# A change to a kernel

A Trainium2 kernel in raw Bass for eight cores. Each change is traced through the code before it is run; then its result is given, and at the end why.

## The inputs

From the reference program:

~~~python
D_MODEL = 2048
BATCH = 2
SEQ = 8192
DEPTH = 1
HEAD_DIM = 128
BLOCK = 128
EPS = 1e-6
DIL_PATTERNS = ((128, 1), (512, 4), (2048, 16))
N_GROUPS = len(DIL_PATTERNS)
A_HEADS_PER_GROUP = 8
A_HEADS = N_GROUPS * A_HEADS_PER_GROUP
A_WIDTH = A_HEADS * HEAD_DIM
A_OUT = A_HEADS_PER_GROUP * HEAD_DIM
B_Q_HEADS = 16
B_KV_HEADS = 2
B_GROUP = B_Q_HEADS // B_KV_HEADS
B_WINDOW = 128
B_Q_WIDTH = B_Q_HEADS * HEAD_DIM
B_KV_WIDTH = B_KV_HEADS * HEAD_DIM
D_FF = 4 * D_MODEL
N_ATTN_HEADS = B_Q_HEADS + A_HEADS
OFF_QA = 0
OFF_KA = OFF_QA + A_WIDTH
OFF_VA = OFF_KA + A_WIDTH
OFF_QB = OFF_VA + A_WIDTH
OFF_KB = OFF_QB + B_Q_WIDTH
OFF_VB = OFF_KB + B_KV_WIDTH
OFF_GA = OFF_VB + B_KV_WIDTH
OFF_GB = OFF_GA + D_MODEL
IN_COLS = OFF_GB + D_MODEL
kernel_name = "hybrid_dilated_swa_sink_gated_block"
def setup_inputs(seed: int = 0) -> dict:
    key = jax.random.key(seed)
    ks = jax.random.split(key, 15)
    f32 = jnp.float32
    def w(k, shape, fan_in):
        return jax.random.normal(k, shape, f32) * (fan_in ** -0.5)
    def gain(k, shape):
        return 1.0 + 0.1 * jax.random.normal(k, shape, f32)
    return {
        "x": jax.random.normal(ks[0], (BATCH, SEQ, D_MODEL), f32),
        "norm1_g": gain(ks[1], (DEPTH, D_MODEL)),
        "w_in": w(ks[2], (DEPTH, D_MODEL, IN_COLS), D_MODEL),
        "q_norm_a": gain(ks[3], (DEPTH, HEAD_DIM)),
        "k_norm_a": gain(ks[4], (DEPTH, HEAD_DIM)),
        "q_norm_b": gain(ks[5], (DEPTH, HEAD_DIM)),
        "k_norm_b": gain(ks[6], (DEPTH, HEAD_DIM)),
        "sinks_b": 0.5 * jax.random.normal(ks[7], (DEPTH, B_Q_HEADS), f32),
        "w_branch_a": w(ks[8], (DEPTH, A_OUT, D_MODEL), A_OUT),
        "w_branch_b": w(ks[9], (DEPTH, B_Q_WIDTH, D_MODEL), B_Q_WIDTH),
        "w_out": w(ks[10], (DEPTH, D_MODEL, D_MODEL), D_MODEL),
        "norm2_g": gain(ks[11], (DEPTH, D_MODEL)),
        "w_ff1": w(ks[12], (DEPTH, D_MODEL, D_FF), D_MODEL),
        "w_ff2": w(ks[13], (DEPTH, D_FF, D_MODEL), D_FF),
    }
~~~

## The kernel

This version passes the check below. Parts that the changes do not touch are left out, as marked.

~~~python
import math
from contextlib import ExitStack
from dataclasses import dataclass
import numpy as np
import ml_dtypes
import concourse.bass as bass
import concourse.mybir as mybir
from concourse.bass_utils import run_bass_kernel_spmd
F32 = mybir.dt.float32
BF16 = mybir.dt.bfloat16
AF = mybir.ActivationFunctionType
ALU = mybir.AluOpType
D = 2048
NCH = 16
TOWN = 2048
TEXT = 4096
DFF = 8192
EPS = 1e-6
NEG = -1.0e9
N_CORES = 8
OFF_QA, OFF_KA, OFF_VA, OFF_QB, OFF_KB, OFF_VB, OFF_GA, OFF_GB = 0, 3072, 6144, 9216, 11264, 11520, 11776, 13824
IN_COLS = 15872
class Grp:
    def __init__(self, name, d, halo, nheads):
        self.name, self.d, self.halo, self.nheads = name, d, halo, nheads
        self.start = TOWN - halo
        self.L = (halo + TOWN) // d
        self.Lq = TOWN // d
        self.nb = self.Lq // 128 + 1
        self.nblk = d * self.nb
        self.ktot = halo + TOWN
# ... lines 32 to 34 left out
GB = Grp("b", 1, 128, 2)
AGRPS = [GA0, GA1, GA2]
def alibi_slopes():
    i = np.arange(1, 41, dtype=np.float32)
    return (2.0 ** (-8.0 * i / 40)).astype(np.float32)
NPIECE = 124
NV = {"a0": 8, "a1": 8, "a2": 8, "b": 2}
STEPS, NG, TAIL, QLEAD = 160, 128, 20, 6
# ... lines 43 to 45 left out
    done = 0
# ... lines 47 to 50 left out
        done = want
# ... lines 52 to 56 left out
    for kind, i in jobs:
# ... lines 58 to 61 left out
    def __init__(self, nc, base, limit):
        self.nc, self.base, self.limit, self.n = nc, base, limit, 0
    def at(self, name, shape, dtype, off):
        nbytes = int(np.prod(shape[1:])) * (4 if dtype == F32 else 2)
        assert off % 32 == 0 and self.base + off + nbytes <= self.limit, (name, off, nbytes)
        self.n += 1
        return self.nc.alloc_sbuf_tensor_at(f"{name}_{self.n}", list(shape), dtype, offset=self.base + off)
def ap_of(t):
    return t if isinstance(t, bass.AP) else t[:]
def custom_ap(base_ap, extra_off, dims):
    a = ap_of(base_ap)
    return bass.AP(a.tensor, a.offset + extra_off, [list(a.ap[0])] + [list(x) for x in dims])
class Q:
    def __init__(self, eng):
        self.eng, self.seen = eng, {}
    def wait_ge(self, sem, value):
        if self.seen.get(sem.name, 0) < value:
            self.seen[sem.name] = value
            self.eng.wait_ge(sem, value)
# ... lines 81 to 103 left out
    def __init__(self, n, limits):
        self.free, self.usable, self.limits = list(range(n)), set(range(n)), limits
        self.of, self.use, self.next = {}, {}, 0
        self.total = [0] * 16
# ... lines 108 to 121 left out
NOST = 6
# ... lines 123 to 126 left out
        self.done = {}
# ... lines 128 to 143 left out
    def add(self, kind, **kw):
        it = Item(kind, **kw)
        self.order.append(it)
        return it
    def load(self, upto=NPIECE):
        for p in self.slots.fill(upto):
            s = self.slots.of[p]
            self.add("wload", i=p, stage=s, n=self.slots.use[p], mm=self.slot_done.get(s, ()))
    def release(self, pieces, mm):
        for p, ev in zip(pieces, mm):
            s = self.slots.of[p]
            self.slot_done[s] = ev
            self.slot_last[s] = len(self.order)
            if s in self.slots.usable:
                self.slots.free.append(s)
        self.load()
    def main_bank(self):
        b = self.main % self.ring
        self.main += 1
        return b
    def flush(self):
        while self.pending:
            it = self.pending.pop(0)
            if it.kind == "ep":
                lo, cnt = self.sum_ring
                b = lo + self.nsum % cnt
                self.nsum += 1
                it.sum_bank, it.sum_free = b, self.bank_free[b]
                self.bank_free[b] = ("f_ln", it.n)
            self.order.append(it)
# ... lines 174 to 188 left out
    def proj(self, piece, t0, n, dst, halo_copy=False, **kw):
        self.nf += 1
        b = self.main_bank()
        it = Item("proj", n=self.nf, pieces=(piece,), t0=t0, ncols=n, bank=b, bank_free=self.bank_free[b],
                  job=dst, halo_copy=halo_copy, **kw)
        self.order.append(it)
        self.flush()
        self.add("proj2", job=it)
        self.bank_free[b] = ("f_out", self.nf)
        self.pending.append(Item("ep", n=self.nf, job=it))
# ... lines 199 to 216 left out
    def put_out(self, it, idx):
        s = self.no % NOST
        self.no += 1
        it.stage, it.stage_use, it.pieces = s, self.o_uses[s], (idx,)
        self.o_uses[s] += 1
        self.o_stored[idx].append((s, 16 * self.o_uses[s]))
    def add_pv(self, st):
        g, h, _, is_b, slot, _ = UNITS[st // 4]
        it = self.add("pv", i=st // 4, j=st % 4, n=st)
        if is_b:
            self.put_out(it, slot)
        return [(h, c) for c in range(4)] if g is GA2 and st % 4 == 3 else []
    def add_fin(self, h, c):
        self.put_out(self.add("fin", i=h, j=c), h)
    def build(self):
        self.norm_stage()
        self.key_stage()
        self.attention_stage()
# ... lines 235 to 239 left out
        def va(sl, j):
            nonlocal vb
            self.values(GA2, j, tuple(4 * sl + i for i in range(4)), 512, 512 * sl, vb % 4)
            vb += 1
        def tr(j):
            for half in range(2):
                b = 4 + (2 * j + half) % 4
                self.add("tr", i=j, j=half, bank=b, bank_free=self.bank_free[b])
                self.bank_free[b] = ("x_tc1", j + 1) if half else ("x_tc0", j + 1)
# ... lines 249 to 287 left out
    def v_slab(self, g, pieces, ncols, col0):
        for blk in range(g.nblk):
            r, jb = divmod(blk, g.nb)
            t0 = g.start + g.d * 128 * jb + r
            self.flush()
            self.values(g, blk, pieces, ncols, col0, self.main_bank(), t0, t0 == TOWN - 128)
        self.v_stored[g.name] = list(self.stage_uses)
        self.release(pieces, [("v_mm", self.nv)] * len(pieces))
# ... lines 296 to 343 left out
        def job(kind, i):
            p = piece_of[kind, i // 4]
            if kind == "q":
                self.proj(p, TOWN + 512 * (i % 4), 512, ("q", UNITS[i // 4][0], i // 4, 512 * (i % 4)),
                          first=i % 4 == 0)
                ev = ("f_mm", self.nf)
            else:
                self.gate(i, p)
                ev = ("g_mm", self.ng)
            if last_of[kind, i // 4] == (kind, i):
                self.release((p,), [ev])
        self.add("prep", i=0)
        self.add("prep", i=1)
        for kind, i in plan:
# ... lines 358 to 398 left out
TSLOT = 12
B11, B21, B22, T1, T2, T3, T4 = range(7)
PRODUCT = {"P1": (0, "A11", B11, True), "P2": (0, "A12", B21, False), "P6": (1, "S2", T2, True),
           "P7": (1, "A21", T3, False), "P4": (1, "A22", T4, False), "P5": (2, "S1", T1, True),
           "P3": (2, "S4", B22, False)}
BRANCH = {"a11": (6, "Wa0", 0), "a12": (7, "Wa0", 1), "a21": (6, "Wa1", 0), "a22": (7, "Wa1", 1)}
QUARTER = {"11": (0, 0), "12": (0, 1), "21": (1, 0), "22": (1, 1)}
# ... lines 406 to 418 left out
class Tail:
    def __init__(self, plan):
        self.quads = []
        nd = ne = nu = na = ncb = 0
        for p in range(2):
            stages = [("D", 0), ("E", 0)] + [(k, s) for s in range(4) for k in "UY"]
            for kind, s in stages:
                src = 80 * p + 8 if kind == "U" else len(self.quads) - 8
                for n in range(8):
                    self.quads.append(Quad(len(self.quads), p, kind, n, s, nd, ne, nu, na, ncb, src))
                    nd += kind == "D"
                    ne += kind == "E"
                    nu += kind == "U"
                    na += kind in "EY"
                    ncb += kind in "DEU"
        self.prod, nprod, release = {}, 0, []
# ... lines 435 to 453 left out
        for q in self.quads:
            for name in self.blocks(q) + ["S1", "S2", "S4"]:
                if n < TSLOT:
                    k, ev = first[n], None
                else:
                    i, was, done = freed[n - TSLOT]
                    k, ev = self.slot[i, was], (done, 4 * i + 4)
                self.slot[q.i, name], self.slot_free[q.i, name] = k, ev
                if name[0] != "S":
# ... lines 463 to 465 left out
    def blocks(self, q):
        return ["A21", "A22", "A11", "A12"] + (["Wa0", "Wa1"] if q.kind == "D" else [])
    def products(self, q):
        names = [(q.i, "P1")]
        if q.i and self.quads[q.i - 1].kind != "D":
            names.append((q.i - 1, "P4"))
        if q.kind == "D":
            rest = ["P6", "P5", "a11", "a12", "P7", "P2", "a21", "a22", "P3", "P4"]
        else:
            rest = ["P6", "P5", "P2", "P7", "P3"] + (["P4"] if q.i == 159 else [])
        return names + [(q.i, x) for x in rest]
def area_of(n):
    return (n + 6) % 8
SLOPES = alibi_slopes()
UNITS = []
# ... lines 481 to 485 left out
NU = len(UNITS)
def attn_blocks(g, f):
    if g.d == 1:
        return [(128 * (4 * f + j), 4 * f + j, 4 * f + j + 1, 4 * f + j, 4 * f + j + 1) for j in range(4)]
    if g.d == 4:
        return [(512 * f + 128 * j, 5 * f + j, 5 * f + j + 1, 5 * f + j, 5 * f + j + 1) for j in range(4)]
    return [(128 * r, 2 * r, 2 * r + 1, r, 16 + r) for r in range(4 * f, 4 * f + 4)]
def count_steps(kind_of):
    seen, out = {}, []
    for st in range(STEPS):
        k = kind_of(st)
        seen[k] = seen.get(k, 0) + 1
        out.append((k, seen[k]))
    return out
def step_kind(st):
    g = UNITS[st // 4][0]
    return "b" if g is GB else "a0" if g is GA0 else "a12"
STEP_N = count_steps(step_kind)
OUT_FREE = {"b": "o_b", "a0": "o_a0", "a12": "o_add"}
SUM_FREE = {"b": "r_ln", "a0": "d_copy", "a12": "d_add"}
def build_program():
    nc = bass.Bass("TRN2", target_bir_lowering=False, dynamic_dma_scratch_size=4096)
    def dram(name, shape, dt, kind):
        return nc.dram_tensor(name, list(shape), dt, kind=kind).ap()
# ... lines 510 to 533 left out
    quads = tail.quads
    psum = [nc.alloc_psum_tensor(f"bank{i}", [128, 512], F32) for i in range(8)]
    CB = 4224
# ... lines 537 to 545 left out
    A = Area(nc, CB + 1216, 229344)
    W0, OWN, HAL = 0, 32768, 98304
    RX = HAL + 65536
    VST = RX + 32768
    G1 = VST + 4096
    RTAB = G1 + 8192
# ... lines 552 to 563 left out
    KEYB = {"a0": 4352, "a1": 5120, "a2": 8192, "b": 4352}
# ... lines 565 to 574 left out
    PT = [A.at(f"PT{i}", [128, 1024], BF16, off + 16384 + 2048 * i) for i in range(2)]
# ... lines 576 to 578 left out
    PS = [A.at(f"PS{i}", [128, 512], BF16, (W0 + 31744, off + 20480)[i]) for i in range(2)]
# ... lines 580 to 584 left out
    tw = [A.at(f"tw{i}", [128, 1024], BF16, W0 + 2048 * i) for i in range(TSLOT)]
    s1 = [A.at(f"s1{i}", [128, 512], F32, W0 + 24576 + 2048 * i) for i in range(2)]
    t16 = A.at("t16", [128, 512], F32, W0 + 28672)
    U = A.at("U", [128, 7, 8, 512], BF16, OWN)
    t15 = A.at("t15", [128, 512], F32, OWN + 57344)
    r2b = A.at("r2b", [128, 1024], F32, OWN + 59392)
    x12 = [A.at(f"x12{i}", [128, 512], BF16, OWN + 63488 + 1024 * i) for i in range(2)]
    H = A.at("H", [128, 7, 8, 512], BF16, HAL)
    ACC = HAL + 57344
    acc = [A.at(f"acc{i}", [128, 2, 1024], F32, ACC + 8192 * i) for i in range(8)]
    oA = [A.at(f"oA{p}", [128, 8, 1024], BF16, ACC + (0, 49152)[p]) for p in range(2)]
    gt = [[A.at(f"gt{p}{i}", [128, 2, 2, 1024], F32, ACC + (16384, 0)[p] + 16384 * i) for i in range(2)]
# ... lines 597 to 600 left out
    S = {}
    es = ExitStack()
    def sems(*names):
        for name in names:
            S[name] = es.enter_context(nc.semaphore(name))
    sems("c_id", "c_g1", "c_gvec", "c_sink", "c_g2", "c_rtab")
    for pre, n in (("x_in", 3), ("w_in", TSLOT), ("v_out", 8), ("k_out", 2), ("z_out", 6), ("o_out", NOST), ("o_in", 5),
                   ("gt_in", 2), ("xr_in", 8), ("y_out", 8)):
        sems(*[f"{pre}{i}" for i in range(n)])
    sems(*[f"kin_{g.name}" for g in AGRPS + [GB]], *[f"vin_{g.name}" for g in AGRPS + [GB]])
    sems("ones", "x_sq", "x_ln", "x_rstd", "x_norm", "x_tr", "x_tc0", "x_tc1", "hb", "gvs", "esx")
    sems("v_mm", "v_act", "v_dve", "f_mm", "f_sq", "f_sum", "f_ln", "f_rb", "f_out", "g_mm", "g_act", "g_dve")
    sems("e_c", "e_p", "s_mm", "p_exp", "p_t", "p_s", "pv_mm", "ps_mm", "r_ln", "r_rec", "o_b", "o_a0", "d_copy",
         "o_add", "d_add", "n_ln", "n_rec", "o_fin")
    sems("prod", "wsum", "snap", "t16", "t15", "comb", "ocomb")
    sems("sig", "m_ga", "m_c", "m_gb", "m_add")
    sems("acc_t", "acc11", "acc22", "acc12", "acc21", "h2", "sqe", "sqacc", "hl_hi", "hl_lo", "n2_sum", "n2_ln", "n2_exp")
    sems("uc", "u_relu", "u_act", "u12", "vmul", "rmul")
    def after(e, ev):
        if ev:
            e.wait_ge(S[ev[0]], ev[1])
    def weight(p):
        return w[plan.slots.of[p]]
    def weight_in(e, p):
        e.wait_ge(S[f"w_in{plan.slots.of[p]}"], 16 * plan.slots.use[p])
    def hsl(c, t0, n):
        return hH[:, c, t0:t0 + n] if t0 < TOWN else hO[:, c, t0 - TOWN:t0 - TOWN + n]
    def perm(tile, d, L, u0, n):
        if d == 1:
            return tile[:, u0:u0 + n]
        return custom_ap(tile, u0 // d, [[1, n // d], [L, d]])
    def step_free(st, names, bank):
        if st == 0:
            return plan.attn_free[bank]
        kind, n = STEP_N[st - 1]
        return names[kind], n
    def head_slots(e, idx, stored, sem):
        for s, v in stored[idx]:
            e.wait_ge(S[f"{sem}{s}"], v)
    nquad = len(quads)
    def prod_done(e, i, name):
        e.wait_ge(S["prod"], tail.prod[i, name])
    def slot_ready(e, q, name):
        ev = tail.slot_free[q.i, name]
        k = tail.slot[q.i, name]
        if ev:
            e.wait_ge(S["prod"], ev[0])
            e.wait_ge(S["wsum"], ev[1])
        else:
            after(e, plan.slot_done[k // 2])
            if k in plan.slot_done:
                after(e, plan.slot_done[k])
    def block_in(e, q, name):
        k = tail.slot[q.i, name]
        old = plan.slots.total[k] if k < len(w) else 0
        e.wait_ge(S[f"w_in{k}"], 16 * (old + tail.slot_use[q.i, name]))
    def wblock(q, name):
        return tw[tail.slot[q.i, name]]
    def weight_sum(e, eng, q, x):
        name, a, b, op = (("S1", "A21", "A22", ALU.add), ("S2", "S1", "A11", ALU.subtract),
                          ("A21", "A11", "A21", ALU.subtract), ("S4", "A12", "S2", ALU.subtract))[x]
        for src in (a, b):
            if src[0] == "A":
                block_in(e, q, src)
        e.wait_ge(S["wsum"], 4 * q.i + x)
        if name[0] == "S":
            slot_ready(e, q, name)
        eng.tensor_tensor(out=wblock(q, name)[:], in0=wblock(q, a)[:], in1=wblock(q, b)[:], op=op).then_inc(S["wsum"], 1)
    def head_comb(e, eng, p, x):
        if p:
            prod_done(e, quads[80 * p - 9].i, "P4")
        e.wait_ge(S["ocomb"], 4 * p + x)
        if x == 0:
# ... lines 674 to 684 left out
        eng.tensor_tensor(out=H[:, o, :, :], in0=H[:, a, :, :], in1=H[:, b, :, :],
                          op=ALU.subtract).then_inc(S["ocomb"], 1)
    def operand_in(e, q, op, c):
        if q.kind == "D":
# ... lines 689 to 692 left out
            return
        by = quads[q.src + c]
        if op in (T1, T2, T3, T4):
            e.wait_ge(S["comb"], 4 * by.kc + {T1: 1, T3: 2, T2: 3, T4: 4}[op])
# ... lines 697 to 702 left out
    def operand_free(e, q):
        if q.kind == "D" and q.p == 0:
            e.wait_ge(S["g_mm"], NG)
        else:
            prod_done(e, quads[q.i - q.n - 1].i, "P4")
    def nsqacc(q, x):
        return 30 * q.p + max(0, 4 * q.n + x + 1 - 2)
    def pe_program(eng):
# ... lines 711 to 811 left out
        def bank_ready(q, r):
            b = 3 * (q.i % 2) + r
            if q.i < 2:
                after(e, {4: ("p_exp", 2 * STEPS - 1), 5: ("p_exp", 2 * STEPS)}.get(b, plan.bank_free[b]))
                return
            o = quads[q.i - 2]
            if o.kind == "D":
                e.wait_ge(S[("m_gb", "m_c", "m_c")[r]], (4 * o.kd + 2, 3 * o.kd + 3, 3 * o.kd + 2)[r])
            elif o.kind == "U":
                e.wait_ge(S[("u_relu", "uc", "uc")[r]], 3 * o.ku + (1, 3, 2)[r])
            else:
                e.wait_ge(S[("acc11", "acc21", "acc12")[r]], o.ka + 1)
        def product(q, name):
            r, wname, op, first = PRODUCT[name]
            pb = psum[3 * (q.i % 2) + r]
            if wname in ("A11", "A12", "A22"):
                block_in(e, q, wname)
            else:
                e.wait_ge(S["wsum"], 4 * q.i + {"S1": 1, "S2": 2, "A21": 3, "S4": 4}[wname])
            if first:
                bank_ready(q, r)
            elif name == "P2":
                e.wait_ge(S["snap"], q.i + 1)
            elif name == "P7":
                e.wait_ge(S["t16"], q.i + 1)
            elif name == "P3":
                e.wait_ge(S["t15"], q.i + 1)
            elif q.kind == "D":
                e.wait_ge(S["m_c"], 3 * q.kd + 1)
            elif q.kind == "U":
                e.wait_ge(S["uc"], 3 * q.ku + 1)
            else:
                e.wait_ge(S["acc22"], q.ka + 1)
            src = U if q.kind in "EY" else H
            for c in range(8):
                operand_in(e, q, op, c)
                mm = eng.matmul(psum[3 * (q.i % 2) + r][:, :], lhsT=wblock(q, wname)[:, 128 * c:128 * c + 128],
                                rhs=src[:, op, c, :], start=first and c == 0, stop=c == 7,
                                skip_group_check=not first)
            mm.then_inc(S["prod"], 1)
# ... lines 852 to 880 left out
    def act_program(eng):
# ... lines 882 to 994 left out
        def snapshot(q):
            if q.i >= 2:
# ... lines 997 to 1001 left out
                else:
                    e.wait_ge(S["t16"], o.i + 1)
                    e.wait_ge(S["t15"], o.i + 1)
                    e.wait_ge(S["acc_t"], 3 * o.ka + 3)
            else:
                after(e, plan.slot_done[6])
            prod_done(e, q.i, "P1")
            eng.copy(out=s1[q.i % 2][:], in_=psum[3 * (q.i % 2)][:, :]).then_inc(S["snap"], 1)
        def sigmoids(kd):
            p, n = divmod(kd, 8)
            e.wait_ge(S[f"gt_in{kd % 2}"], 32 * (kd // 2 + 1))
            for j in range(2):
                g = gt[p][kd % 2][:, j, :, :]
                eng.activation(out=g, in_=g, func=AF.Sigmoid).then_inc(S["sig"], 1)
        def second_norm(q, x):
            o, t = QUARTER[x]
            y = ("11", "22", "12", "21").index(x)
            a = acc[area_of(q.n)][:, o, 512 * t:512 * t + 512]
            e.wait_ge(S["acc" + x], q.ka + 1)
            e.wait_ge(S["c_g2"], 16)
            if x == "12":
# ... lines 1023 to 1035 left out
            else:
# ... lines 1037 to 1040 left out
                elif q.p:
                    e.wait_ge(S["u_act"], 96)
                    e.wait_ge(S["vmul"], 32)
                else:
                    for z in range(NOST):
# ... lines 1046 to 1048 left out
        def up(q, x):
            y = ("11", "22", "21").index(x)
            operand_free(e, q)
            if x == "11":
                prod_done(e, q.i, "P2")
                src, dst = psum[3 * (q.i % 2)][:, :], rt[0][:]
                e.wait_ge(S["sqacc"], 30 * (q.p + 1))
                e.wait_ge(S["u_act"], 3 * q.ku)
            else:
                src = dst = t15[:] if x == "22" else s1[q.i % 2][:]
                e.wait_ge(S["uc"], 3 * q.ku + y + 1)
            if q.s == 0 and q.n in (4, 5):
                e.wait_ge(S["n2_sum"], 2 * q.p + 2)
            eng.activation(out=dst, in_=src, func=AF.Relu).then_inc(S["u_relu"], 1)
            e.wait_ge(S["u_relu"], 3 * q.ku + y + 1)
            eng.activation(out=U[:, (B11, B22, B21)[y], q.n, :], in_=dst, func=AF.Square).then_inc(S["u_act"], 1)
        def norm_factors(p):
            for t in range(2):
                r = r2b[:, 512 * t:512 * t + 512]
                e.wait_ge(S["n2_sum"], 2 * p + t + 1)
                eng.activation(out=r, in_=psum[6 + t][:, :], func=AF.Ln, scale=1.0 / D, bias=EPS).then_inc(S["n2_ln"], 1)
            for t in range(2):
                r = r2b[:, 512 * t:512 * t + 512]
                e.wait_ge(S["n2_ln"], 2 * p + t + 1)
                eng.activation(out=vb[t], in_=r, func=AF.Exp).then_inc(S["n2_exp"], 1)
            for t in range(2):
                r = r2b[:, 512 * t:512 * t + 512]
                eng.activation(out=r, in_=r, func=AF.Exp, scale=-1.0).then_inc(S["n2_exp"], 1)
# ... lines 1077 to 1096 left out
    def gate_stage_free(e, job):
        e.wait_ge(S[f"z_out{job.stage}"], 16 * job.stage_use)
        if job.stage_use == 0 and job.stage < 2:
            for s in (2 * job.stage, 2 * job.stage + 1):
                e.wait_ge(S[f"v_out{s}"], 16 * plan.v_total[s])
        elif job.stage_use == 0:
            e.wait_ge(S["f_sum"], plan.nf)
            e.wait_ge(S["f_out"], plan.nf)
    def dve_program(eng):
# ... lines 1106 to 1108 left out
        for it in order:
# ... lines 1110 to 1139 left out
            elif k == "ep":
                job = it.job
                nn, r = job.ncols, rb[(n - 1) % 3][:, 0:job.ncols]
                src = psum[job.bank][:, 0:nn]
                e.wait_ge(S["f_rb"], n)
                if job.job[0] == "k":
# ... lines 1146 to 1159 left out
                if g.d > 1:
                    src = src.rearrange("p (u r) -> p u r", r=g.d)
                    r = r.rearrange("p (u r) -> p u r", r=g.d)
                eng.scalar_tensor_tensor(out=dst, in0=src, scalar=gcol, in1=r, op0=ALU.mult,
                                         op1=ALU.mult).then_inc(S["f_out"], 1)
            elif k == "gate2" and it.job.stage % 2 == 1:
# ... lines 1166 to 1169 left out
            elif k == "scores":
                u, f = it.i, it.j
                g, p, s = UNITS[u][0], n % 2, u % 2
                if g is GA2:
                    e_prev = custom_ap(Ep[s], 0, [[0, 4], [1, 128]])
                elif g.d == 4 or f == 0:
                    e_prev = Ep[s][:]
                else:
# ... lines 1178 to 1229 left out
                    eng.tensor_tensor(out=ov, in0=po, in1=ov, op=ALU.add).then_inc(S["o_add"], 1)
                    e.wait_ge(S["ps_mm"], n + 1)
                    e.wait_ge(S["d_copy"], 4 * (h + 1))
                    e.wait_ge(S["d_add"], nadd)
                    eng.tensor_tensor(out=dv, in0=pd, in1=dv, op=ALU.add).then_inc(S["d_add"], 1)
                    nadd += 1
            elif k == "fin":
                h, c = it.i, it.j
                cs = slice(512 * c, 512 * c + 512)
                e.wait_ge(S["n_rec"], 4 * h + c + 1)
                e.wait_ge(S["o_add"], 8 * (h + 1))
                out_stage_free(e, it)
                eng.tensor_tensor(out=ost[it.stage][:], in0=Oacc[:, cs], in1=Dacc[:, cs],
                                  op=ALU.mult).then_inc(S["o_fin"], 1)
            elif k == "ocomb":
                for x in range(4):
                    head_comb(e, eng, 0, x)
            elif k == "tsum":
                for x in range(4):
                    weight_sum(e, eng, quads[0], x)
        def bank(q, r):
            return psum[3 * (q.i % 2) + r][:, :]
        def kept_sums(q, x):
            e.wait_ge(S["snap"], q.i + 1)
            prod_done(e, q.i, "P6" if x == "t16" else "P5")
            if q.i == 0:
                if x == "t16":
                    for z in range(NOST):
                        e.wait_ge(S[f"o_out{z}"], 16 * plan.o_uses[z])
                else:
                    e.wait_ge(S["g_mm"], NG)
            if x == "t15" and q.i and quads[q.i - 1].kind == "U":
                e.wait_ge(S["u_act"], 3 * quads[q.i - 1].ku + 2)
            eng.tensor_tensor(out=(t16 if x == "t16" else t15)[:], in0=bank(q, 1 if x == "t16" else 2),
                              in1=s1[q.i % 2][:], op=ALU.add).then_inc(S[x], 1)
        def combine(q, x):
            buf = H if q.kind == "E" else U
            n = 4 * q.kc + x
            f = x12[q.kc % 2][:]
            if x == 0:
                if q.kind == "E":
                    e.wait_ge(S["h2"], 4 * q.ke + 3)
                elif q.kind == "U":
                    e.wait_ge(S["u12"], q.ku + 1)
                    e.wait_ge(S["u_act"], 3 * q.ku + 1)
                else:
                    e.wait_ge(S["m_add"], 4 * q.kd + 3)
                operand_free(e, q)
                o, a, b = T1, f, buf[:, B11, q.n, :]
            elif x == 1:
                if q.kind == "U":
                    e.wait_ge(S["u_act"], 3 * q.ku + 2)
                o, a, b = T3, buf[:, B22, q.n, :], f
            elif x == 2:
                e.wait_ge(S["comb"], 4 * q.kc + 1)
                o, a, b = T2, buf[:, B22, q.n, :], buf[:, T1, q.n, :]
            else:
                if q.kind == "E":
                    e.wait_ge(S["h2"], 4 * q.ke + 4)
                elif q.kind == "U":
                    e.wait_ge(S["u_act"], 3 * q.ku + 3)
                    if q.s == 0 and q.n >= 6:
                        e.wait_ge(S["vmul"], 32 * q.p + 16)
                else:
                    e.wait_ge(S["m_add"], 4 * q.kd + 4)
                e.wait_ge(S["comb"], 4 * q.kc + 3)
                o, a, b = T4, buf[:, B21, q.n, :], buf[:, T2, q.n, :]
            eng.tensor_tensor(out=buf[:, o, q.n, :], in0=a, in1=b, op=ALU.subtract).then_inc(S["comb"], 1)
        def next_sum(q, x):
            if q.i + 1 < nquad:
                weight_sum(e, eng, quads[q.i + 1], x)
        def merge_quad(q):
            p, kd = q.p, q.kd
            g = gt[p][kd % 2]
            def gate(j, x):
                o, t = QUARTER[x]
                return g[:, j, o, 512 * t:512 * t + 512]
            def branch_a(x):
                b, _, _ = BRANCH["a" + x]
                prod_done(e, q.i, "a" + x)
                e.wait_ge(S["sig"], 2 * kd + 2)
                eng.tensor_tensor(out=gate(0, x), in0=psum[b][:, :], in1=gate(0, x), op=ALU.mult).then_inc(S["m_ga"], 1)
            def gate_b(x, src):
                e.wait_ge(S["sig"], 2 * kd + 2)
                eng.tensor_tensor(out=gate(1, x), in0=src, in1=gate(1, x), op=ALU.mult).then_inc(S["m_gb"], 1)
            def merged(x, dst):
                eng.tensor_tensor(out=dst, in0=gate(0, x), in1=gate(1, x), op=ALU.add).then_inc(S["m_add"], 1)
            operand_free(e, q)
            kept_sums(q, "t16")
            kept_sums(q, "t15")
            branch_a("11")
            branch_a("12")
            next_sum(q, 0)
            prod_done(e, q.i, "P7")
            e.wait_ge(S["t15"], q.i + 1)
            eng.tensor_tensor(out=t15[:], in0=bank(q, 1), in1=t15[:], op=ALU.add).then_inc(S["m_c"], 1)
            e.wait_ge(S["m_c"], 3 * kd + 1)
            gate_b("22", t15[:])
            next_sum(q, 1)
            next_sum(q, 2)
            prod_done(e, q.i, "P2")
            gate_b("11", bank(q, 0))
            e.wait_ge(S["m_ga"], 4 * kd + 1)
            e.wait_ge(S["m_gb"], 4 * kd + 2)
            merged("11", U[:, B11, q.n, :])
            branch_a("21")
            next_sum(q, 3)
            branch_a("22")
            e.wait_ge(S["m_ga"], 4 * kd + 4)
            merged("22", U[:, B22, q.n, :])
            prod_done(e, q.i, "P3")
            e.wait_ge(S["t16"], q.i + 1)
            eng.tensor_tensor(out=t16[:], in0=bank(q, 2), in1=t16[:], op=ALU.add).then_inc(S["m_c"], 1)
            e.wait_ge(S["m_c"], 3 * kd + 2)
            gate_b("12", t16[:])
            e.wait_ge(S["m_gb"], 4 * kd + 3)
            merged("12", x12[q.kc % 2][:])
            combine(q, 0)
            combine(q, 1)
            combine(q, 2)
            prod_done(e, q.i, "P4")
            eng.tensor_tensor(out=s1[q.i % 2][:], in0=bank(q, 1), in1=s1[q.i % 2][:], op=ALU.add).then_inc(S["m_c"], 1)
            e.wait_ge(S["m_c"], 3 * kd + 3)
            gate_b("21", s1[q.i % 2][:])
            e.wait_ge(S["m_gb"], 4 * kd + 4)
            merged("21", U[:, B21, q.n, :])
            combine(q, 3)
        def acc_of(q, x):
            o, t = QUARTER[x]
            return acc[area_of(q.n)][:, o, 512 * t:512 * t + 512]
        def acc_ready(q):
            if q.kind == "E":
                e.wait_ge(S[f"xr_in{area_of(q.n)}"], 16 * (q.p + 1))
            elif q.s == 0:
                e.wait_ge(S["vmul"], 32 * q.p + 32)
            else:
                e.wait_ge(S["acc21"], q.ka - 7)
        def acc_kept(q):
            acc_ready(q)
            for x, t, done in (("22", t15, "t15"), ("12", t16, "t16"), ("21", s1[q.i % 2], "t16")):
                e.wait_ge(S[done], q.i + 1)
                if q.kind == "Y" and q.s:
                    e.wait_ge(S["acc" + x], q.ka - 7)
                a = acc_of(q, x)
                eng.tensor_tensor(out=a, in0=a, in1=t[:], op=ALU.add).then_inc(S["acc_t"], 1)
        def acc_sum(q, x):
            name, r, kept = {"11": ("P2", 0, 0), "22": ("P7", 1, 1), "12": ("P3", 2, 2), "21": ("P4", 1, 3)}[x]
            prod_done(e, q.i, name)
            e.wait_ge(S["acc_t"], 3 * q.ka + kept)
            a = acc_of(q, x)
            eng.tensor_tensor(out=a, in0=bank(q, r), in1=a, op=ALU.add).then_inc(S["acc" + x], 1)
        def up21(q):
            prod_done(e, q.i, "P4")
            e.wait_ge(S["snap"], q.i + 1)
            eng.tensor_tensor(out=s1[q.i % 2][:], in0=bank(q, 1), in1=s1[q.i % 2][:], op=ALU.add).then_inc(S["uc"], 1)
        def split_squares(p):
            for t in range(2):
                sq_ = r2b[:, 512 * t:512 * t + 512]
                hi, lo = hl[t]
                e.wait_ge(S["sqacc"], 30 * p + 30)
                prod_done(e, quads[80 * p + 15].i, "P4")
                eng.tensor_copy(out=hi, in_=sq_).then_inc(S["hl_hi"], 1)
                e.wait_ge(S["hl_hi"], 2 * p + t + 1)
                eng.tensor_tensor(out=lo, in0=sq_, in1=hi, op=ALU.subtract).then_inc(S["hl_lo"], 1)
        for q in quads:
            if q.kind == "D":
                if q.i:
                    acc_sum(quads[q.i - 1], "21") if quads[q.i - 1].kind == "Y" else None
                merge_quad(q)
                continue
            prev = quads[q.i - 1]
            if prev.kind in "EY":
                acc_sum(prev, "21")
            elif prev.kind == "U":
                up21(prev)
            kept_sums(q, "t16")
            if prev.kind in "EU":
                combine(prev, 3)
            kept_sums(q, "t15")
            if q.kind in "EY":
                acc_kept(q)
            for x in range(3):
                next_sum(q, x)
            if q.kind == "U":
                prod_done(e, q.i, "P7")
                e.wait_ge(S["t15"], q.i + 1)
                eng.tensor_tensor(out=t15[:], in0=bank(q, 1), in1=t15[:], op=ALU.add).then_inc(S["uc"], 1)
                next_sum(q, 3)
                prod_done(e, q.i, "P3")
                e.wait_ge(S["t16"], q.i + 1)
                eng.tensor_tensor(out=t16[:], in0=bank(q, 2), in1=t16[:], op=ALU.add).then_inc(S["uc"], 1)
                e.wait_ge(S["uc"], 3 * q.ku + 2)
                eng.scalar_tensor_tensor(out=x12[q.kc % 2][:], in0=t16[:], scalar=0.0, in1=t16[:], op0=ALU.max,
                                         op1=ALU.mult).then_inc(S["u12"], 1)
                for x in range(3):
                    combine(q, x)
                if q.s == 0 and q.n == 0:
                    split_squares(q.p)
            else:
                acc_sum(q, "11")
                acc_sum(q, "22")
                next_sum(q, 3)
                acc_sum(q, "12")
                if q.kind == "E":
                    for x in range(3):
                        combine(q, x)
                elif q.s == 3 and q.p == 0 and 3 <= q.n < 7:
                    head_comb(e, eng, 1, q.n - 3)
        acc_sum(quads[-1], "21")
    def out_stage_free(e, it):
        e.wait_ge(S[f"o_out{it.stage}"], 16 * it.stage_use)
        if it.stage_use == 0 and it.stage >= 3:
            after(e, plan.slot7_done)
    def sp_program(eng):
        e = Q(eng)
        nb_b = nfin = 0
        def xload(j):
            if j >= 3:
                e.wait_ge(S["x_norm"], j - 2)
            eng.dma_start(out=xt[j % 3][:], in_=xe[128 * j:128 * j + 128, :]).then_inc(S[f"x_in{j % 3}"], 16)
        eng.dma_start(out=ident[:], in_=ident_in[:, :]).then_inc(S["c_id"], 16)
        for it in order:
# ... lines 1452 to 1485 left out
            elif k == "vload":
# ... lines 1487 to 1493 left out
                if it.g is GA2:
                    for jb in range(2):
                        src = vn["a2"][it.i, TOWN * jb:TOWN * jb + TOWN, :].rearrange("(p r) c -> p r c", r=16)
                        eng.dma_start(out=Vt["a2"][:, 16 * jb:16 * jb + 16, :], in_=src).then_inc(sem, 16)
                else:
                    eng.dma_start(out=Vt[it.g.name][:, :, :], in_=vn[it.g.name][it.i]).then_inc(sem, 16)
# ... lines 1500 to 1507 left out
        def heads_in(p):
            t0 = 1024 * p
            for op, i0, t in ((B11, 8, 0), (B21, 16, 0), (B22, 16, 1), (T3, 8, 1)):
                k = 4 if op == T3 else 1 + op
                eng.dma_start(out=H[:, op, :, :],
                              in_=oTd[i0:i0 + 8, :, t0 + 512 * t:t0 + 512 * t + 512].rearrange("i p t -> p i t")
                              ).then_inc(S[f"o_in{k}"], 16)
        def branch_heads_in(p):
            eng.dma_start(out=oA[p][:, :, :], in_=oTd[0:8, :, 1024 * p:1024 * p + 1024].rearrange("i p t -> p i t")
                          ).then_inc(S["o_in0"], 16)
        def gates_in(kd):
            p, n = divmod(kd, 8)
            for j in range(2):
                eng.dma_start(out=gt[p][kd % 2][:, j, :, :],
                              in_=gz[16 * j + n:16 * j + n + 9:8, :, 1024 * p:1024 * p + 1024].rearrange(
                                  "h p t -> p h t")).then_inc(S[f"gt_in{kd % 2}"], 16)
        def residual_in(p, n):
            eng.dma_start(out=acc[area_of(n)][:, :, :],
                          in_=xT_in[n:n + 9:8, :, 1024 * p:1024 * p + 1024].rearrange("h p t -> p h t")
                          ).then_inc(S[f"xr_in{area_of(n)}"], 16)
        def store(p, n, o, t, count):
            eng.dma_start(out=out[n + 8 * o, :, 1024 * p + 512 * t:1024 * p + 512 * (t + count)],
                          in_=acc[area_of(n)][:, o, 512 * t:512 * (t + count)]).then_inc(S[f"y_out{area_of(n)}"], 16)
        e.wait_ge(S["s_mm"], 2 * STEPS)
        e.wait_ge(S["p_t"], 2 * STEPS)
# ... lines 1533 to 1541 left out
        for p in range(2):
# ... lines 1543 to 1557 left out
            for n in (0, 1) if p else (2, 3):
                prod_done(e, d7.i, "a22")
                residual_in(p, n)
            for n in (2, 3) if p else (4, 5):
# ... lines 1562 to 1566 left out
            if p:
                for n in (6, 7):
                    e.wait_ge(S[f"y_out{area_of(n)}"], 48)
                    residual_in(p, n)
            else:
                prod_done(e, quads[71].i, "P4")
                heads_in(1)
            for n in range(8):
# ... lines 1575 to 1598 left out
    def out_store(eng, it):
        eng.dma_start(out=oTd[it.pieces[0], :, 512 * it.j:512 * it.j + 512], in_=ost[it.stage][:]
                      ).then_inc(S[f"o_out{it.stage}"], 16)
    def pool_program(eng):
        e = Q(eng)
        def wload(p, s, freed):
            after(e, freed)
            eng.dma_start(out=w[s][:], in_=w_in[p]).then_inc(S[f"w_in{s}"], 16)
        def block_load(q, name):
            slot_ready(e, q, name)
            if q.kind == "D" and name[0] == "W":
                src = w_ba[q.n, int(name[2])]
            else:
                x = ("A21", "A22", "A11", "A12").index(name)
                src = {"D": w_bb, "E": w_out, "U": w_ff1, "Y": w_ff2}[q.kind][8 * q.s + q.n, x]
            eng.dma_start(out=wblock(q, name)[:], in_=src).then_inc(S[f"w_in{tail.slot[q.i, name]}"], 16)
        def add_squares(q, x):
            y = ("11", "22", "12", "21").index(x)
            if q.n == 0 and y < 2:
                return
            m = nsqacc(q, y)
            t = QUARTER[x][1]
            dst = r2b[:, 512 * t:512 * t + 512]
            e.wait_ge(S["sqe"], 4 * q.ke + y + 1)
            e.wait_ge(S["sqacc"], m - 1)
            eng.tensor_tensor(out=dst, in0=dst, in1=rt[m % 2][:], op=ALU.add).then_inc(S["sqacc"], 1)
        def scale_up(p, m):
            t, rest = divmod(m, 16)
            n, o = divmod(rest, 2)
            t = 1 - t
            a = acc[area_of(n)][:, o, 512 * t:512 * t + 512]
            e.wait_ge(S["n2_exp"], 4 * p + 2)
            e.wait_ge(S["h2"], 32 * p + 32)
            e.wait_ge(S["sqe"], 32 * p + 32)
            eng.tensor_tensor(out=a, in0=a, in1=vb[t], op=ALU.mult).then_inc(S["vmul"], 1)
        def scale_down(q, x):
            o, t = QUARTER[x]
            a = acc[area_of(q.n)][:, o, 512 * t:512 * t + 512]
            e.wait_ge(S["acc" + x], q.ka + 1)
            e.wait_ge(S["n2_exp"], 4 * q.p + 4)
            eng.tensor_tensor(out=a, in0=a, in1=r2b[:, 512 * t:512 * t + 512], op=ALU.mult).then_inc(S["rmul"], 1)
        for it in order:
            if it.kind == "wload":
                if it.i == 4:
                    e.wait_ge(S["x_in2"], 16)
                wload(it.i, it.stage, it.mm)
            elif it.kind == "tload":
                for name in tail.blocks(quads[0]):
                    block_load(quads[0], name)
            elif it.kind == "gate2":
                job = it.job
                e.wait_ge(S["g_dve" if job.stage % 2 else "g_act"], job.evict_n)
                eng.dma_start(out=gz[job.i, :, 512 * job.j:512 * job.j + 512], in_=zst[job.stage][:]
                              ).then_inc(S[f"z_out{job.stage}"], 16)
        for name in tail.blocks(quads[1]):
            block_load(quads[1], name)
        nv = 0
        for q in quads:
            prev = quads[q.i - 1]
            if q.i and prev.kind == "E":
                add_squares(prev, "21")
            elif q.i and prev.kind == "Y" and prev.s == 3:
                scale_down(prev, "21")
            for name in tail.blocks(quads[q.i + 2]) if q.i + 2 < nquad else []:
                block_load(quads[q.i + 2], name)
                if q.kind == "U" and q.s == 0 and q.n >= 2 and nv < 32 * q.p + 32:
                    scale_up(q.p, nv - 32 * q.p)
                    nv += 1
            if q.kind == "U" and q.s == 0 and q.n >= 2:
                for _ in range(2):
                    if nv < 32 * q.p + 32:
                        scale_up(q.p, nv - 32 * q.p)
                        nv += 1
            if q.kind == "E":
                for x in ("11", "22", "12"):
                    add_squares(q, x)
            elif q.kind == "Y" and q.s == 3:
                for x in ("11", "22", "12"):
                    scale_down(q, x)
        scale_down(quads[-1], "21")
    with nc.Block() as block:
        @block.sync
        def _(e):
            sp_program(e)
        @block.gpsimd
        def _(e):
            pool_program(e)
        @block.scalar
        def _(e):
            act_program(e)
        @block.vector
        def _(e):
            dve_program(e)
        @block.tensor
        def _(e):
            pe_program(e)
    return nc
def piece_columns():
    out = []
# ... lines 1698 to 1711 left out
    for kind, i in c_order()[0]:
        out.append(("c", qcol[i] if kind == "q" else OFF_GA + 128 * i, 0))
    return out
def tile_w_in(w):
    out = np.empty((NPIECE, 128, 2048), np.float32)
    for i, (kind, c0, c) in enumerate(piece_columns()):
        if kind == "c":
            out[i] = w[:, c0:c0 + 128].reshape(16, 128, 128).transpose(1, 0, 2).reshape(128, 2048)
        else:
            nk, ncol = (4, 512) if kind == "v" else (8, 256)
            out[i] = w[128 * nk * c:128 * nk * (c + 1), c0:c0 + ncol].reshape(nk, 128, ncol).transpose(
                1, 0, 2).reshape(128, 2048)
    return out
def quad_blocks(w, nq):
    t = w.reshape(2, 8, 128, 2, nq, 128).transpose(4, 3, 0, 2, 1, 5).reshape(nq, 2, 2, 128, 1024)
    return np.ascontiguousarray(np.stack([t[:, 1, 0], t[:, 1, 1], t[:, 0, 0], t[:, 0, 1]], axis=1))
def make_rtab(has_prev):
    kk = np.arange(128)[:, None].astype(np.float64)
    qq = np.arange(128)[None, :].astype(np.float64)
    cur = np.where(qq >= kk, -(qq - kk), NEG)
    prev_a = np.where(qq <= kk, -(128 + qq - kk), NEG)
    prev_b = np.where(qq < kk, -(128 + qq - kk), NEG)
    neg = np.full((128, 128), NEG)
    ha = prev_a if has_prev else neg
    hb = prev_b if has_prev else neg
    return np.ascontiguousarray(np.stack([cur, prev_a, prev_b, ha, hb], axis=1).astype(np.float32))
# ... lines 1738 to 1767 left out
_CACHE = {}
def kernel(**inputs):
    if "nc" not in _CACHE:
        _CACHE["nc"] = build_program()
    nc = _CACHE["nc"]
    maps = make_in_maps(**inputs)
    res = run_bass_kernel_spmd(nc, maps, core_ids=list(range(N_CORES)))
    outp = np.zeros((2, 4 * TOWN, D), np.float32)
    for c in range(N_CORES):
        b, s = divmod(c, 4)
        outp[b, s * TOWN:(s + 1) * TOWN] = res.results[c]["out"].reshape(D, TOWN).T
    return outp
~~~

## The check

Each version is built for the chip and then run in the instruction-level simulator with its race detector on. The run must end, and the outputs must be finite and agree with the reference within bounds. A version can fail by a data race, a semaphore race, a deadlock, NaN or inf, wrong values, a read of memory that it has not written, or a refusal by the build. The simulator fills memory that was never written with NaN and refuses most reads of bytes that still belong to an earlier tile.

## Change 1, to the kernel above

~~~diff
--- before.py
+++ after.py
@@ -1260,6 +1260,8 @@
                     e.wait_ge(S["g_mm"], NG)
             if x == "t15" and q.i and quads[q.i - 1].kind == "U":
                 e.wait_ge(S["u_act"], 3 * quads[q.i - 1].ku + 2)
+            elif q.i and quads[q.i - 1].kind == "Y":
+                e.wait_ge(S["acc_t"], 3 * quads[q.i - 1].ka + 3)
             eng.tensor_tensor(out=(t16 if x == "t16" else t15)[:], in0=bank(q, 1 if x == "t16" else 2),
                               in1=s1[q.i % 2][:], op=ALU.add).then_inc(S[x], 1)
         def combine(q, x):
@@ -1357,24 +1359,21 @@
         def acc_of(q, x):
             o, t = QUARTER[x]
             return acc[area_of(q.n)][:, o, 512 * t:512 * t + 512]
-        def acc_ready(q):
+        def acc_kept(q):
+            e.wait_ge(S[f"xr_in{area_of(q.n)}"], 16 * (q.p + 1))
+            for x, t, done in (("21", s1[q.i % 2], "t16"), ("12", t16, "t16"), ("22", t15, "t15")):
+                e.wait_ge(S[done], q.i + 1)
+                a = acc_of(q, x)
+                eng.tensor_tensor(out=a, in0=a, in1=t[:], op=ALU.add).then_inc(S["acc_t"], 1)
+        def acc_sum(q, x):
+            name, r, kept = {"11": ("P2", 0, 0), "22": ("P7", 1, 3), "12": ("P3", 2, 2), "21": ("P4", 1, 1)}[x]
+            prod_done(e, q.i, name)
             if q.kind == "E":
                 e.wait_ge(S[f"xr_in{area_of(q.n)}"], 16 * (q.p + 1))
             elif q.s == 0:
                 e.wait_ge(S["vmul"], 32 * q.p + 32)
             else:
-                e.wait_ge(S["acc21"], q.ka - 7)
-        def acc_kept(q):
-            acc_ready(q)
-            for x, t, done in (("22", t15, "t15"), ("12", t16, "t16"), ("21", s1[q.i % 2], "t16")):
-                e.wait_ge(S[done], q.i + 1)
-                if q.kind == "Y" and q.s:
-                    e.wait_ge(S["acc" + x], q.ka - 7)
-                a = acc_of(q, x)
-                eng.tensor_tensor(out=a, in0=a, in1=t[:], op=ALU.add).then_inc(S["acc_t"], 1)
-        def acc_sum(q, x):
-            name, r, kept = {"11": ("P2", 0, 0), "22": ("P7", 1, 1), "12": ("P3", 2, 2), "21": ("P4", 1, 3)}[x]
-            prod_done(e, q.i, name)
+                e.wait_ge(S["acc" + x], q.ka - 7)
             e.wait_ge(S["acc_t"], 3 * q.ka + kept)
             a = acc_of(q, x)
             eng.tensor_tensor(out=a, in0=bank(q, r), in1=a, op=ALU.add).then_inc(S["acc" + x], 1)
@@ -1406,7 +1405,7 @@
             if prev.kind in "EU":
                 combine(prev, 3)
             kept_sums(q, "t15")
-            if q.kind in "EY":
+            if q.kind == "E":
                 acc_kept(q)
             for x in range(3):
                 next_sum(q, x)
@@ -1637,6 +1636,16 @@
             e.wait_ge(S["acc" + x], q.ka + 1)
             e.wait_ge(S["n2_exp"], 4 * q.p + 4)
             eng.tensor_tensor(out=a, in0=a, in1=r2b[:, 512 * t:512 * t + 512], op=ALU.mult).then_inc(S["rmul"], 1)
+        def add_kept(q, x):
+            n, src, done = {"21": (1, s1[q.i % 2], "snap"), "12": (2, t16, "t16"), "22": (3, t15, "t15")}[x]
+            o, t = QUARTER[x]
+            a = acc[area_of(q.n)][:, o, 512 * t:512 * t + 512]
+            e.wait_ge(S[done], q.i + 1)
+            if q.s:
+                e.wait_ge(S["acc" + x], q.ka - 7)
+            else:
+                e.wait_ge(S["vmul"], 32 * q.p + 32)
+            eng.tensor_tensor(out=a, in0=a, in1=src[:], op=ALU.add).then_inc(S["acc_t"], 1)
         for it in order:
             if it.kind == "wload":
                 if it.i == 4:
@@ -1653,14 +1662,20 @@
         for name in tail.blocks(quads[1]):
             block_load(quads[1], name)
         nv = 0
+        kept_at = {"A21": "21", "A22": "12", "A11": "22"}
         for q in quads:
             prev = quads[q.i - 1]
+            if q.kind == "Y" and (q.i + 2 >= nquad or quads[q.i + 2].kind == "D"):
+                for x in ("21", "12", "22"):
+                    add_kept(q, x)
             if q.i and prev.kind == "E":
                 add_squares(prev, "21")
             elif q.i and prev.kind == "Y" and prev.s == 3:
                 scale_down(prev, "21")
             for name in tail.blocks(quads[q.i + 2]) if q.i + 2 < nquad else []:
                 block_load(quads[q.i + 2], name)
+                if q.kind == "Y" and quads[q.i + 2].kind != "D" and name in kept_at:
+                    add_kept(q, kept_at[name])
                 if q.kind == "U" and q.s == 0 and q.n >= 2 and nv < 32 * q.p + 32:
                     scale_up(q.p, nv - 32 * q.p)
                     nv += 1
~~~

### Trace

1. Hunks in order.
 - `kept_sums` gains `elif q.i and quads[q.i - 1].kind == "Y"` with a wait on `acc_t` up to `3 * ka + 3`. It touches t15, t16 and s1.
 - `acc_ready` goes. `acc_kept` keeps only the `xr_in` wait and adds in the order 21, 12, 22.
 - `acc_sum` gets `kept` values 0, 3, 2, 1 for 11, 22, 12, 21, and its own readiness wait: `xr_in`, `vmul`, or `acc`+x up to `ka - 7`.
 - The vector loop calls `acc_kept` only for E.
 - Pool gains `add_kept`, which adds s1, t16 or t15 into `acc` and increments `acc_t`.
 - The Pool loop calls it three times per Y quad: after the loads of A21, A22 and A11 of quad q+2, or at the top when q+2 is a D quad or absent.

2. Numbering. A pass has D (8 quads), E (8), then U and Y alternating by 8. In pass 0, E is quads 8 to 15 with ka 0 to 7, U s=0 is 16 to 23, Y s=0 is 24 to 31 with ka 8 to 15, and Y s=3 is 72 to 79 with ka 32 to 39. Pass 1 has E with ka 40 to 47 and Y with ka 48 to 79. Each E or Y quad adds three to `acc_t`, so quad ka takes it from 3ka to 3ka+3.
 Every Y quad must call `add_kept` exactly three times. Quads 78, 79, 158 and 159 take the top branch (80 and 81 are D, 160 and 161 are absent). For the others, `kept_at` names A21, A22 and A11, and `blocks` of a non-D quad returns all of those once. The count is right, in the order 21, 12, 22 on both branches.

3. Do the `kept` numbers name the right add? "21" comes first and needs 3ka+1, "12" second with 3ka+2, "22" third with 3ka+3. `acc_kept` for E uses the same order. "11" has no kept term and waits for 3ka. All four agree.

4. Two engines now increment `acc_t`; can a wait be met by the wrong one?
 - Vector to Pool: at quad 24 Pool waits `vmul` up to 32. Its `scale_up` waits for `h2` and `sqe` at 32, which follow the E quads' final sums, and vector issued E's `acc_t` increments before those sums. Value 24 is complete first.
 - Pool to vector: before E quad ka=40 increments, vector ran `acc_sum(q, "22")` for ka=39, waiting for 120.
 - Back again at ka=48: `h2` at 64 orders it.
 Within a Pool run, each core does its shares in order and an instruction completes when all eight have, so a later add cannot complete before an earlier one. The counts are unambiguous.

5. Reads of the kept operands by Pool. s1 is written by the snapshot, and `add_kept` "21" waits `snap` up to q.i+1. t16 and t15 wait for their own semaphores at q.i+1. In a Y quad vector does not rewrite any of the three; only `up21`, the U branch and `merge_quad` do so, for U and D quads.

6. Could they be overwritten while Pool still reads?
 - Case quad 25: `kept_sums` for t16 sees prev = quad 24, kind Y, ka 8, and waits `acc_t` up to 27, which is all three Pool adds of quad 24. The `elif` applies to both x, since the first condition needs prev U.
 - Case quad 32 (U after Y 31): the same wait, at 48; vector's later writes of t15 and t16 in that quad follow it on the vector queue, and ScalarE's Relu of t15 waits for `uc`, which vector raises after it.
 - Case quad 80 (D after Y 79): `merge_quad` calls `kept_sums` first, waiting for 120.
 - s1: the snapshot of q+2 rewrites the same parity. The printed last branch waits `acc_t` up to `3 * o.ka + 3`; its partner branches are partly left out, but this branch holds t16, t15 and acc_t together, which fits an o of kind E or Y.
 For prev E, readers and writer are all on the vector queue, and E's `acc_sum` "22" and "12" have already waited for the three adds.

7. The accumulators. For s=0, Pool's own `scale_up` last wrote the area, and `add_kept` waits the full `vmul` 32p+32. Issue covers this: U s=0 quads n=2 to 7 offer six calls each, 36 in all, against 32 needed, before the first Y. For s=1, quad 40 has ka=16; each add waits `acc`+x up to 9, the sum of ka=8 on the same area and quarter. Then vector's sum waits for the Pool add. The "11" quarter gets no `add_kept` in a Y quad; `acc_sum` now waits `vmul` or `acc11` up to ka-7, so dropping `acc_ready` leaves no gap. `scale_down` waits `acc`+x at ka+1, after both.

8. Deadlock: Pool now blocks inside the loads. What do the loads of q+2 wait for? The allocator's freed list is partly left out, but `freed[n - TSLOT]`, seven slots per non-D quad and the product order allow a reading, if the list follows product order. With 12 slots, the blocks of q+2 take freed entries 7q+2 to 7q+5 (D extras cancel). The releases run P1(q) at 7q-1, P4(q-1) at 7q, P6 at 7q+1, P5 at 7q+2, P2 at 7q+3, P7 at 7q+4, P3 at 7q+5. So the A21 load waits P5, A22 waits P2, A11 waits P7, A12 waits P3.
 The dangerous edge is P4(q): it waits `acc22` at ka+1, which waits Pool's "22". That add sits after the A11 load, needing P7(q) and, by `slot_ready`, `wsum` at 4q+4, which vector issues in quad q-1. P7 waits `t16` and `wsum`, and P5 needs neither `acc22` nor `acc_t` of this quad. The A12 load follows the add. No cycle forms there.

9. Vector side of the same question. At quad q it runs `acc_sum(prev, "21")`, `kept_sums`, then `next_sum` for q+1, whose blocks Pool issued in iteration q-1. Pool's "12" and "22" need `t16` and `t15` of q, both before any vector wait on `acc_t` of q. `scale_down(prev, "21")` needs P4(q-1), which depends on `acc22` of q-1, already fed by Pool. At quads 78 and 79 the adds precede D loads and `scale_down`; they need only snap, t16 and t15 of q. The very first Y (24) has prev U: t15 waits `u_act`, independent of Pool's new work.

10. Legality. Pool reads and writes only SBUF float32 tiles of [128, 512], all starting at partition 0; no PSUM operand. The names s1, t16, t15, acc and QUARTER are all in scope. The Trainium skill's GPSIMD page warns that one Pool instruction does not order another core's writes; each core here reads only its own partitions, and `vmul` is awaited regardless. Shared-port blocking between vector and Pool costs time only.

11. Weighing. The riskiest new access is Pool's read of t15 and t16 while vector moves on; the new `acc_t` wait in `kept_sums` closes it, and the snapshot's `acc_t` wait closes s1. The remaining doubt is the left-out release order in step 8. The forecast is a pass.

Verdict before the run: it passes the check (chance of passing: 88 in 100).

### Result

The version passed the check. It also gave the right result on a Trainium2 chip.

## Why change 1 passed

A near version deadlocked:

~~~text
DeadlockException: Deadlock detected!
simulate(): machine quiescent with 5 timeline(s) still parked — deadlock:
  Core 0: DVE waits for PL, PL waits for DVE.
  Core 0: DVE is stuck at I-16434 (EventSemaphore, just before kernel.py:1379): acc_t (Sem227) is 119 and must be >= 120. PL I-2819 (TensorTensor, kernel.py:1648) would add 1, but comes 3 instructions after I-2816, where PL is stuck; 120 more instructions would add to it.
[cut]
~~~

From that version to this one:

~~~diff
--- before.py
+++ after.py
@@ -1666,5 +1666,5 @@
         for q in quads:
             prev = quads[q.i - 1]
-            if q.kind == "Y" and q.i + 2 >= nquad:
+            if q.kind == "Y" and (q.i + 2 >= nquad or quads[q.i + 2].kind == "D"):
                 for x in ("21", "12", "22"):
                     add_kept(q, x)
@@ -1675,5 +1675,5 @@
             for name in tail.blocks(quads[q.i + 2]) if q.i + 2 < nquad else []:
                 block_load(quads[q.i + 2], name)
-                if q.kind == "Y" and name in kept_at:
+                if q.kind == "Y" and quads[q.i + 2].kind != "D" and name in kept_at:
                     add_kept(q, kept_at[name])
                 if q.kind == "U" and q.s == 0 and q.n >= 2 and nv < 32 * q.p + 32:
~~~

The easy place to break is quads 78 and 79, where the quad two ahead is of kind D. Pool runs its queue in order, so an `add_kept` placed after a block load inherits that load's slot waits. In a Y quad, vector's `acc_sum(q, "22")` waits for all three kept adds, and `P4` then waits `acc22`.

The line that keeps it right is `if q.kind == "Y" and (q.i + 2 >= nquad or quads[q.i + 2].kind == "D"):`. It issues a quad's three adds before the loads of the D quad two ahead. The companion test `quads[q.i + 2].kind != "D"` stops them being repeated inside the loads.

The near version lacked both tests. Its vector engine stood at `acc_t` 119, needing 120, which is 3·39+3: the third add of ka 39, quad 79. Pool was stuck three instructions before that add, and vector and Pool waited for each other. Likely Pool stood at a slot wait for a block of D quad 81 that needs a product or weight sum behind vector; the message does not name that wait, and the slot order is partly left out.

For non-D loads the third add follows the A11 load, which the passing run shows does not close such a cycle. The rule, an in-order queue plus a circular wait, comes from the code and the message.

The trace in hindsight. The forecast was right. Steps 8 and 9 decided it: step 9 says that at quads 78 and 79 "the adds precede D loads", which is what the near version lacked, though it never says what the other order would do.

A recount bears out step 2: its numbering and its four top-branch quads are right. Step 9 is false in one clause, "they need only snap, t16 and t15 of q": at quads 78 and 79 `q.s` is 3, so each add also waits `acc`+x up to `ka - 7`. Those are the sums of quads 62 and 63, which vector issues before `t16` of q, so the conclusion stands. Step 9's "the adds precede D loads" holds for the loads of the quad two ahead; quad 79's adds still follow the loads of quad 80, which Pool issues in iteration 78.

Step 8's freed-entry order and step 6's snapshot branch rested on left-out lines; the run settles that neither deadlocks nor races in the simulator. The chip gave the right result too.

To carry over. When compute is moved onto an in-order queue that also issues prefetch loads, check for each kind of upcoming quad that the slot waits ahead of the compute do not depend on its result, especially where the prefetched quad has extra blocks.
